# A change to a kernel

A Trainium2 kernel in raw Bass. Each change is traced through the code before it is run; then its result is given, and at the end why.

## The inputs

From the reference program:

~~~python
D_MODEL = 1024
BATCH = 1
SEQ = 1024
DEPTH = 1
DEC_BATCH = 1
DEC_SEQ = 32
PAST_LEN = 256
CHUNK = 64
HEAD_DIM = 64
H_A = 8
KV_A = 2
GROUP_A = H_A // KV_A
WINDOW = 128
WIN_CHUNKS = WINDOW // CHUNK
BAND = (WIN_CHUNKS + 1) * CHUNK
H_B = 8
SB_BLOCK = 128
N_BUCKETS = 32
MAX_DIST = 128
D_FF = ((8 * D_MODEL + 3 * 256 - 1) // (3 * 256)) * 256
W_QA = H_A * HEAD_DIM
W_KVA = KV_A * HEAD_DIM
W_B = H_B * HEAD_DIM
PROJ_SIZES = (W_QA, W_KVA, W_KVA, W_B, W_B, W_B, D_MODEL, D_MODEL)
PROJ_WIDTH = sum(PROJ_SIZES)
SCALE = 1.0 / math.sqrt(HEAD_DIM)
EPS = 1e-6
NEG = -1e30
kernel_name = 'hybrid_swa_sink_stickbreak_streaming_step'
_drawn_inputs = setup_inputs
def setup_inputs(seed: int = 0) -> dict:
    key = jax.random.key(seed)
    ks = jax.random.split(key, 20)
    f32 = jnp.float32
    nrm = lambda k, shape, s: jax.random.normal(k, shape, f32) * s
    gain = lambda k: 1.0 + nrm(k, (DEPTH, D_MODEL), 0.05)
    return {
        'x_prompt': nrm(ks[0], (BATCH, SEQ, D_MODEL), 1.0),
        'x_sample': nrm(ks[1], (DEC_BATCH, DEC_SEQ, D_MODEL), 1.0),
        'cache_swa_k': nrm(ks[2], (DEPTH, DEC_BATCH, WINDOW, KV_A, HEAD_DIM), 1.0),
        'cache_swa_v': nrm(ks[3], (DEPTH, DEC_BATCH, WINDOW, KV_A, HEAD_DIM), 1.0),
        'cache_sb_k': nrm(ks[4], (DEPTH, DEC_BATCH, PAST_LEN, H_B, HEAD_DIM), 1.0),
        'cache_sb_v': nrm(ks[5], (DEPTH, DEC_BATCH, PAST_LEN, H_B, HEAD_DIM), 1.0),
        'rel_bias': nrm(ks[6], (N_BUCKETS, H_A), 0.3),
        'attn_sink': nrm(ks[7], (DEPTH, H_A), 0.5),
        'norm_mix_pre': gain(ks[8]),
        'norm_mix_post': gain(ks[9]),
        'norm_ffn_pre': gain(ks[10]),
        'norm_ffn_post': gain(ks[11]),
        'w_in': nrm(ks[12], (DEPTH, D_MODEL, PROJ_WIDTH), D_MODEL ** -0.5),
        'w_branch_a': nrm(ks[13], (DEPTH, W_QA, D_MODEL), W_QA ** -0.5),
        'w_branch_b': nrm(ks[14], (DEPTH, W_B, D_MODEL), W_B ** -0.5),
        'w_out': nrm(ks[15], (DEPTH, D_MODEL, D_MODEL), D_MODEL ** -0.5),
        'w_gate_up': nrm(ks[16], (DEPTH, D_MODEL, 2 * D_FF), D_MODEL ** -0.5),
        'w_down': nrm(ks[17], (DEPTH, D_FF, D_MODEL), D_FF ** -0.5),
    }
def setup_inputs(seed=0):
    import zlib
    import numpy as np
    out = dict(_drawn_inputs(seed))
    spreads = {}
    factors = {'attn_sink': 64.0}
    for name, (base, spread) in spreads.items():
        noise = np.random.default_rng([zlib.crc32(name.encode()), seed]).standard_normal(out[name].shape)
        drawn = base * np.exp(spread * noise) if base else spread * noise
        out[name] = __import__('jax').numpy.asarray(drawn.astype(out[name].dtype))
    for name, factor in factors.items():
        out[name] = (out[name] * factor).astype(out[name].dtype)
    return out
~~~

## The kernel

This version passes the check below. Parts that the changes do not touch are left out, as marked.

~~~python
from contextlib import ExitStack
import math
import numpy as np
import concourse.bass as bass
from concourse import mybir
ACT = mybir.ActivationFunctionType
ALU = mybir.AluOpType
AX = mybir.AxisListType
F32 = mybir.dt.float32
F32R = mybir.dt.float32r
P = 128
D = 1024
SEQ = 1024
DEC = 32
# ... lines 15 to 25 left out
TOKENS = SEQ + DEC
NCH = 3
CW = TOKENS // NCH
KT = D // P
NBLK = SEQ // P
NT = NBLK + 1
ROWS = [P] * NBLK + [DEC]
REL = 384
HALF = 512
# ... lines 35 to 41 left out
def past(count):
    return count + CREDIT
def chunk(c):
    return slice(c * CW, (c + 1) * CW)
def toks(t):
    return slice(t * P, t * P + ROWS[t])
def token_rows(prompt, sample, t):
    return prompt[0, toks(t), :] if t < NBLK else sample[0, :, :]
def build(nc, x_prompt, x_sample, cache_swa_k, cache_swa_v, cache_sb_k, cache_sb_v, rel_bias, attn_sink,
# ... lines 51 to 56 left out
    rel_dram = nc.dram_tensor("rel_scratch", [H_A, REL], F32, kind="Internal").ap()
    def sem(name):
        return outer.enter_context(nc.semaphore(name))
    def sb(ctx, name, shape, dt=F32):
        return ctx.enter_context(nc.sbuf_tensor(name, shape, dt))
    def bank(ctx, name):
        return ctx.enter_context(nc.psum_tensor(name, [P, 512], F32))
    with ExitStack() as outer:
# ... lines 65 to 69 left out
        x_hi = sb(outer, "x_hi", [P, KT, TOKENS], F32R)
        x_lo = sb(outer, "x_lo", [P, KT, TOKENS], F32R)
        with ExitStack() as same:
            w_raw = sb(same, "w_raw", [P, 2, 3, KT, P])
# ... lines 74 to 76 left out
        with ExitStack() as same:
            xtok = sb(same, "xtok", [P, NX, D])
            xn = sb(same, "xn", [P, 2, D])
            junk = sb(same, "junk", [P, D])
# ... lines 81 to 88 left out
        with ExitStack() as ctx:
# ... lines 90 to 176 left out
            def cols(i):
                return slice(parts(i)[0][0], sum(parts(i)[-1]))
            @block.sync
            def _(sp):
# ... lines 181 to 198 left out
                row = rel_dram[0:1, 0:1]
                skewed = bass.AP(tensor=row.tensor, offset=row.offset, ap=[[1, P], [REL, H_A], [1, 2 * P]])
                sp.dma_start(bias_back[:, :, :], skewed).then_inc(bias_loaded, 16)
                with sp.Fori(0, KV_A) as g:
# ... lines 203 to 222 left out
                    for dst, f in ((swa_k_prompt, 0), (swa_v_prompt, HD)):
                        sp.dma_start(dst[0, 0].rearrange("t h d -> t (h d)")[:, bass.ds(c_at, HD)],
                                     kv[:, NBLK - 1, f:f + HD]).then_inc(kv_stored, 16)
                    for dst, f in ((swa_k_sample, 0), (swa_v_sample, HD)):
                        sp.dma_start(dst[0, 0].rearrange("t h d -> t (h d)")[:, bass.ds(c_at, HD)],
                                     kv[0:DEC, NBLK, f:f + HD]).then_inc(kv_stored, 16)
# ... lines 229 to 238 left out
            def _(pool):
                for mine in (lo_done,):
                    pool.sem_inc(mine, CREDIT)
                def lo(g, j):
                    pool.wait_ge(hi_done, past(g * NU + (j + 1)))
                    pool.tensor_tensor(w_lo[:, SLOT[j % NU], :, :], w_raw[:, 1, SLOT[j % NU], :, :], w_hi[:, SLOT[j % NU], :, :].bitcast(F32),
                                       ALU.subtract).then_inc(lo_done, 1)
# ... lines 246 to 265 left out
            def _(act):
                for mine in (hi_done, stack_hi, kc_hi, wt_out, exps, o_out, gate_out, *gate_stored):
                    act.sem_inc(mine, CREDIT)
                def hi(g, j):
# ... lines 270 to 272 left out
                    act.activation(w_hi[:, SLOT[j % NU], :, :], w_raw[:, 1, SLOT[j % NU], :, :],
                                   ACT.Copy).then_inc(hi_done, 1)
                def gate_chunk(g, r):
# ... lines 276 to 278 left out
                    act.activation(gst[:, r % 2, :], gm[c][:, 0:CW], ACT.Copy).then_inc(gate_out, 1)
# ... lines 280 to 284 left out
                for t in range(NT + 1):
                    if t == 3:
                        hi(0, 0)
                    if t < NT:
# ... lines 289 to 295 left out
                        act.activation(stat[0:r, t, 1:2], stat[0:r, t, 0:1], ACT.Sqrt, bias=epst[0:r, 0:1],
                                       scale=1.0 / D).then_inc(rooted, 1)
                    if t >= 1:
                        for half in range(2):
# ... lines 300 to 302 left out
                            act.activation(x_hi[:, 4 * half:4 * half + 4, toks(t - 1)],
                                           tp[n % 4][:, :].rearrange("p (k t) -> p k t", t=P)[:, :, 0:r],
                                           ACT.Copy).then_inc(hi_ready, 1)
                with act.Fori(0, KV_A) as g:
                    hi(g, 1)
                    hi(g, 2)
                    for j in range(NPROJ):
                        for c in range(NCH):
                            act.wait_ge(gemm_done, past(g * CH + (NCH * j + c + 1)))
                            for a in range(2):
# ... lines 313 to 316 left out
                                act.activation(dst, src, ACT.Copy).then_inc(stack_hi, 1)
                        hi(g, 3 + j)
                    act.wait_ge(turned, past(g * TURN + 4))
                    act.activation(kch[:, :], tb[1][:, 0:P], ACT.Copy).then_inc(kc_hi, 1)
                    sent = 0
                    for i in range(NT + 1):
# ... lines 323 to 327 left out
                        if i >= 1:
# ... lines 329 to 340 left out
                            for t in range(2):
                                s, q = 2 * (i - 1) + t, ROWS[i - 1]
                                act.wait_ge(o_done, past(g * NSTEP + (s + 1)))
                                act.activation(ot[:, bass.ds(g * 2 + t, 1), toks(i - 1)].rearrange("p o t -> p (o t)"),
                                               ob[:, 0:q], ACT.Copy).then_inc(o_out, 1)
# ... lines 346 to 470 left out
            def _(dve):
# ... lines 472 to 474 left out
                for t in range(NT + 1):
# ... lines 476 to 484 left out
                    if t >= 1:
                        for half in range(2):
# ... lines 487 to 490 left out
                            dve.tensor_tensor(x_lo[:, ks, toks(t - 1)],
                                              tp[n % 4][:, :].rearrange("p (k t) -> p k t", t=P)[:, :, 0:r],
                                              x_hi[:, ks, toks(t - 1)].bitcast(F32), ALU.subtract).then_inc(lo_ready, 1)
# ... lines 494 to 502 left out
                with dve.Fori(0, KV_A) as g:
                    for j in range(NPROJ):
                        for c in range(NCH):
# ... lines 506 to 508 left out
                            for a in range(2):
                                if j < 2:
                                    dve.tensor_tensor(qs[HD:P, 2 * j + a, chunk(c)], gm[c][a * HD:(a + 1) * HD, 0:CW],
                                                      qs[0:HD, 2 * j + a, chunk(c)].bitcast(F32), ALU.subtract).then_inc(stack_lo, 1)
                                else:
                                    dve.tensor_tensor(kl[a * HD:(a + 1) * HD, chunk(c)], gm[c][0:HD, 0:CW],
                                                      kh[a * HD:(a + 1) * HD, chunk(c)].bitcast(F32), ALU.subtract).then_inc(stack_lo, 1)
# ... lines 516 to 522 left out
                    dve.tensor_tensor(kcl[:, :], tb[1][:, 0:P], kch[:, :].bitcast(F32), ALU.subtract).then_inc(tok_out, 1)
                    dve.wait_ge(bias_ready, 2)
                    for i in range(NT):
                        q = ROWS[i]
                        for t in range(2):
# ... lines 528 to 532 left out
                            dve.scalar_tensor_tensor(lg[0:q, b, :, cols(i)], z, SCALE, bias[0:q, heads, cols(i)],
                                                     ALU.mult, ALU.add).then_inc(z_out, 1)
                            dve.wait_ge(z_out, past(g * NSTEP + (s + 1)))
                            dve.tensor_reduce(st[0:q, b, 0, :], lg[0:q, b, :, cols(i)], AX.X, ALU.max).then_inc(row_max, 1)
# ... lines 537 to 540 left out
                            dve.tensor_tensor(st[0:q, b, 2, :], st[0:q, b, 1, :], sink[0:q, heads], ALU.add).then_inc(sink_arg, 1)
                        for t in range(2):
                            s, b = 2 * i + t, (2 * i + t) % NB
                            dve.wait_ge(exps, past(g * (3 * NSTEP) + 3 * (s + 1)))
                            dve.tensor_tensor(st[0:q, b, 5, :], st[0:q, b, 3, :], st[0:q, b, 4, :], ALU.add).then_inc(den, 1)
# ... lines 546 to 569 left out
        with ExitStack() as ctx:
# ... lines 571 to 641 left out
            def _(sp):
                for mine in (kv_stored,):
                    sp.sem_inc(mine, CREDIT)
                def store(p):
                    sp.wait_ge(turned_out, past(p * NTOK + NTOK))
                    sp.sem_inc(passed, 1)
                    for dst, dst_s, src in ((sb_k_prompt, sb_k_sample, ktok), (sb_v_prompt, sb_v_sample, vtok)):
                        sp.dma_start(dst[0, 0].rearrange("(b t) h d -> t b (h d)", t=P)[:, :, bass.ds(p * P, P)],
                                     src[:, 0:NBLK, :]).then_inc(kv_stored, 16)
                        sp.dma_start(dst_s[0, 0].rearrange("t h d -> t (h d)")[:, bass.ds(p * P, P)],
                                     src[0:DEC, NBLK, :]).then_inc(kv_stored, 16)
# ... lines 653 to 686 left out
            def _(pool):
                pool.sem_inc(lo_done, past(1))
                def lo(p, j):
                    pool.wait_ge(hi_done, past(p * NU + (j + 1)))
                    pool.tensor_tensor(w_lo[:, SLOT[j % NU], :, :], w_raw[:, 1, SLOT[j % NU], :, :], w_hi[:, SLOT[j % NU], :, :].bitcast(F32),
                                       ALU.subtract).then_inc(lo_done, 1)
# ... lines 693 to 702 left out
                pool.tensor_tensor(w_lo[:, 0, :, :], m_raw[0], w_hi[:, 0, :, :].bitcast(F32), ALU.subtract).then_inc(m_lo_done, 1)
            @block.scalar
            def _(act):
# ... lines 706 to 710 left out
                def hi(p, j):
                    so_far, each = {1: (16, 32), 2: (16, 16), 3: (16, 32), 4: (32, 32), 5: (32, 32)}[j]
                    act.wait_ge(raw_loaded[SLOT[j % NU]], p * each + so_far)
                    act.activation(w_hi[:, SLOT[j % NU], :, :], w_raw[:, 1, SLOT[j % NU], :, :],
                                   ACT.Copy).then_inc(hi_done, 1)
                def gate_chunk(p, r):
# ... lines 717 to 719 left out
                    act.activation(gst[:, r % 2, :], gm[c][:, 0:CW], ACT.Copy).then_inc(gate_out, 1)
# ... lines 721 to 748 left out
                def split(c, ks):
                    for k in ks:
                        act.activation(o_hi[:, k, chunk(c)], ot[:, k, chunk(c)], ACT.Copy).then_inc(o_hi_ready, 1)
                def pair(p, final):
# ... lines 753 to 768 left out
                    for a in range(2):
                        act.wait_ge(turned, past(p * NG + a + 1))
                        act.activation(kch[:, a, :], tb[a][:, 0:PAST], ACT.Copy).then_inc(kc_hi, 1)
                    sent = 0
                    for i in range(NT + 1):
# ... lines 774 to 796 left out
                        if i >= 1:
                            act.wait_ge(o_done, past(p * NT + i))
                            act.activation(ot[:, bass.ds(p + H_A // 2, 1), toks(i - 1)].rearrange("p o t -> p (o t)"),
                                           ob[:, 0:ROWS[i - 1]], ACT.Copy).then_inc(o_out, 1)
# ... lines 801 to 933 left out
            def _(dve):
# ... lines 935 to 945 left out
                with dve.Fori(0, NIT) as p:
# ... lines 947 to 952 left out
                    for c in range(NCH):
                        dve.wait_ge(stack_hi, past(p * (2 * NCH) + (NCH + c + 1)))
                        dve.tensor_copy(kvt[:, chunk(c)], gm[c][:, 0:CW])
                        for a in range(2):
                            for half in range(2):
                                rows = slice(half * HD, (half + 1) * HD)
                                last = dve.tensor_tensor(kl[rows, a, chunk(c)], gm[c][a * HD:(a + 1) * HD, 0:CW],
                                                         kh[rows, a, chunk(c)].bitcast(F32), ALU.subtract)
                        last.then_inc(stack_lo, 1)
                    for a in range(2):
                        dve.wait_ge(kc_hi, past(p * 2 + a + 1))
                        dve.tensor_tensor(kcl[:, a, :], tb[a][:, 0:PAST], kch[:, a, :].bitcast(F32), ALU.subtract).then_inc(turned_out, 1)
                    dve.wait_ge(kv_stored, past(p * 64))
                    for n, blocks in enumerate((range(4), range(4, 8), range(8, 9))):
# ... lines 967 to 970 left out
                    for n, blocks in enumerate((range(4), range(4, 8), range(8, 9))):
# ... lines 972 to 990 left out
        with ExitStack() as ctx:
            M_U = 2
            M_NIT = KT // M_U
            M_UC = M_U * NCH
# ... lines 995 to 1000 left out
            with ExitStack() as same:
                sb(same, "m_o_lo_place", [P, KT, TOKENS], F32R)
                sb(same, "m_o_hi_place", [P, KT, TOKENS], F32R)
                m_gate = sb(same, "m_gate", [P, 2, 2, TOKENS])
# ... lines 1005 to 1012 stand in the diff
            sig = sb(ctx, "f_sig", [P, NCH, CW])
            silu = sb(ctx, "f_silu", [P, NCH, CW])
            af = sb(ctx, "f_af", [P, NCH, CW])
            yacc = sb(ctx, "f_yacc", [P, NT, D])
            x1 = sb(ctx, "o_x1", [P, 2, D])
# ... lines 1018 to 1026 stand in the diff
            gain = g_post
            xr = sb(ctx, "o_xr", [P, 2, D])
            o_stat = sb(ctx, "o_stat", [P, NT, 8])
            stat = sb(ctx, "f_stat", [P, NT, 3])
            m_ya = [bank(ctx, f"m_ya{n}") for n in range(NCH)]
            m_yb = [bank(ctx, f"m_yb{n}") for n in range(NCH)]
            yb = list(zip(m_ya, m_yb))
            yn = [xn[:, 0, :], xn[:, 1, :], *(w_raw[:, part, 0, :, :].rearrange("p k n -> p (k n)") for part in range(2)),
                  silu[:, :, :].rearrange("p c t -> p (c t)")[:, 0:D]]
            x1_back = [x1[:, 0, :], x1[:, 1, :], xr[:, 0, :], xr[:, 1, :], g_pre[:, :]]
            NY = len(yn)
            tb = [bank(ctx, f"o_tb{n}") for n in range(2)]
            gm = [yb[0][0], yb[0][1], yb[1][0]]
            dn = [yb[1][1], yb[2][0], yb[2][1]]
            gate_loaded = [sem(f"m_gate_loaded{n}") for n in range(2)]
            gate_ready = sem("m_gate_ready")
            m_y_done = sem("m_y_done")
# ... lines 1044 to 1046 left out
            part_lo = sem("m_part_lo")
            m_passed = sem("m_passed")
            o_raw_loaded = [sem(f"o_raw_loaded{n}") for n in range(NR)]
            gains_loaded = sem("o_gains_loaded")
# ... lines 1051 to 1056 stand in the diff
            o_rooted = sem("o_rooted")
            o_inverted = sem("o_inverted")
            mix_normed = sem("o_mix_normed")
            x1_ready = sem("o_x1_ready")
# ... lines 1061 to 1090 left out
            def _(sp):
                def load(it, j):
                    if j < 2 * G:
                        src = WGU[:, :, bass.ds(it * (G * P) + (j // 2 * P + j % 2 * D_FF), P)]
                        sp.dma_start(raw[:, j % 2, :].rearrange("p (k n) -> p k n", n=P), src).then_inc(raw_loaded[j % 2], 16)
                    else:
                        src = w_down[0, bass.ds(it * (G * P) + (j - 2 * G) * P, P), :]
                        sp.dma_start(raw[:, j % 2, :], src).then_inc(raw_loaded[j % 2], 16)
                def loads(it, ahead):
                    for j in range(2, NU + 2 if ahead else NU):
# ... lines 1101 to 1110 left out
                with sp.Fori(1, M_NIT) as it:
                    for j in range(M_U):
                        sp.wait_ge(m_lo_done, past(it * M_U + (j - M_U + 1)))
                        sp.sem_inc(m_passed, 1)
                        load_branches(sp, it, j)
                        sp.wait_ge(y_free, it * M_UC + j * NCH)
                        sp.sem_inc(m_passed, 1)
                        load_gates(it, j)
# ... lines 1119 to 1131 stand in the diff
                    if t < NT:
                        if t >= 2:
                            sp.wait_ge(x1_ready, t - 1)
                        sp.dma_start(xr[0:ROWS[t], t % 2, :], token_rows(x_prompt, x_sample, t)).then_inc(xr_loaded[t % 2], 16)
                    if t >= 1:
                        sp.wait_ge(x1_ready, t)
                        sp.dma_start(x1_dram[toks(t - 1), :], x1[0:ROWS[t - 1], (t - 1) % 2, :]).then_inc(x1_stored[(t - 1) % 2], 16)
                for n in range(2):
                    sp.wait_ge(x1_stored[n], 16 * len(range(n, NT, 2)))
                sp.wait_ge(mix_normed, NT)
                sp.dma_start(gain[:, :], norm_ffn_post[0:1, :].to_broadcast([P, D])).then_inc(gain_loaded, 16)
                with sp.Fori(0, NIT - 1) as it:
                    loads(it, True)
                loads(NIT - 1, False)
                for t in range(1 - NY, NT):
                    ahead = t + NY - 1
                    if ahead < NT:
                        if ahead >= NY:
                            sp.wait_ge(y_ready, ahead - NY + 1)
                        sp.dma_start(x1_back[ahead % NY][0:ROWS[ahead], :], x1_dram[toks(ahead), :]).then_inc(x1_loaded[ahead % NY], 16)
                    if t >= 0:
                        sp.wait_ge(y_ready, t + 1) if t < NBLK else sp.wait_ge(last_ready, 1)
# ... lines 1154 to 1157 left out
            def _(pool):
                for mine in (lo_done, act_lo, sample_ready):
                    pool.sem_inc(mine, CREDIT)
                for mine in (m_lo_done, part_lo):
                    pool.sem_inc(mine, CREDIT)
                def m_lo(it, j):
                    pool.wait_ge(m_hi_done, past(it * M_U + (j + 1)))
                    pool.tensor_tensor(w_lo[:, j, :, :], m_raw[j], w_hi[:, j, :, :].bitcast(F32),
                                       ALU.subtract).then_inc(m_lo_done, 1)
                def merged(it, ahead):
                    for j in range(M_U):
                        for c in range(NCH):
                            r = j * NCH + c
                            pool.wait_ge(part_hi, past(it * M_UC + (r + 1)))
                            pool.sem_inc(m_passed, 1)
                            m = bass.ds(it * M_U + j, 1)
                            pool.tensor_tensor(x_lo[:, m, chunk(c)].rearrange("p o t -> p (o t)"), mrg[:, r % 2, :],
                                               x_hi[:, m, chunk(c)].bitcast(F32).rearrange("p o t -> p (o t)"),
                                               ALU.subtract).then_inc(part_lo, 1)
                        if ahead:
                            m_lo(it + 1, j)
                m_lo(0, 1)
                with pool.Fori(0, M_NIT - 1) as it:
                    merged(it, True)
                merged(M_NIT - 1, False)
                def lo(it, j):
                    pool.wait_ge(hi_done, past(it * NU + (j + 1)))
                    pool.tensor_tensor(w_lo[:, j % 3, :, :].rearrange("p k n -> p (k n)"), raw[:, j % 2, :], w_hi[:, j % 3, :, :].rearrange("p k n -> p (k n)").bitcast(F32),
                                       ALU.subtract).then_inc(lo_done, 1)
                def act_parts(it, f):
                    for c in range(NCH):
                        pool.wait_ge(act_hi, past(it * (G * NCH) + (f * NCH + c + 1)))
                        pool.tensor_tensor(a_lo[:, f, chunk(c)], af[:, c, :], a_hi[:, f, chunk(c)].bitcast(F32),
                                           ALU.subtract).then_inc(act_lo, 1)
                    pool.wait_ge(act_lo, past(it * (G * NCH) + (f * NCH + NCH)))
                    pool.sem_inc(passed, 1)
                    for part, a in enumerate((a_hi, a_lo)):
                        pool.tensor_copy(a_sample[:, f, part * DEC:(part + 1) * DEC], a[:, f, toks(NBLK)].bitcast(F32)
                                         ).then_inc(sample_ready, 1)
                def step(it, ahead):
                    lo(it, 1)
                    lo(it, 2)
                    act_parts(it, 0)
                    lo(it, 3)
                    lo(it, 4)
                    lo(it, 5)
# ... lines 1204 to 1211 stand in the diff
                step(NIT - 1, False)
                for t in range(NBLK):
                    pool.wait_ge(y_normed, t + 1)
                    pool.wait_ge(x1_loaded[t % NY], 16 * (t // NY + 1))
                    pool.tensor_tensor(yn[t % NY], yn[t % NY], x1_back[t % NY], ALU.add).then_inc(y_ready, 1)
            @block.scalar
            def _(act):
                for mine in (hi_done, sig_ready, act_hi):
                    act.sem_inc(mine, CREDIT)
                def hi(it, j):
# ... lines 1222 to 1228 left out
                    act.activation(w_hi[:, j % 3, :, :].rearrange("p k n -> p (k n)"), raw[:, j % 2, :], ACT.Copy).then_inc(hi_done, 1)
# ... lines 1230 to 1233 left out
                def act_parts(it, f):
                    for c in range(NCH):
                        act.wait_ge(gu_free, it * GU + (NCH + (2 * f + 1) * NCH + c + 1))
                        act.activation(a_hi[:, f, chunk(c)], af[:, c, :], ACT.Copy).then_inc(act_hi, 1)
                def step(it, ahead):
                    hi(it, 1)
                    gate(it, 0)
                    hi(it, 2)
                    act_parts(it, 0)
                    hi(it, 3)
                    gate(it, 1)
                    hi(it, 4)
                    hi(it, 5)
                    act_parts(it, 1)
# ... lines 1248 to 1257 stand in the diff
                def m_hi(it, j):
                    act.wait_ge(m_raw_loaded[j], it * 32 + 32)
                    act.wait_ge(m_y_done, past(it * M_UC + NCH * (j - M_U + 1) if not isinstance(it, int) or it else 0))
                    act.activation(w_hi[:, j, :, :], m_raw[j], ACT.Copy).then_inc(m_hi_done, 1)
# ... lines 1262 to 1264 left out
                def merged(it, ahead):
                    for j in range(M_U):
                        for c in range(NCH):
# ... lines 1268 to 1273 stand in the diff
                        if ahead:
                            m_hi(it + 1, j)
                            gates(it + 1, j)
                act.wait_ge(*b_units_split)
                act.wait_ge(*b_out)
                for k in range(KT):
                    act.activation(o_hi[:, k, chunk(1)], ot[:, k, chunk(1)], ACT.Copy).then_inc(o_hi_ready, 1)
                m_hi(0, 1)
                for k in range(KT):
                    act.activation(o_hi[:, k, chunk(2)], ot[:, k, chunk(2)], ACT.Copy).then_inc(o_hi_ready, 1)
                for j in range(M_U):
                    gates(0, j)
# ... lines 1286 to 1292 stand in the diff
                    if t >= 1:
                        for half in range(2):
                            n = 2 * (t - 1) + half
                            act.wait_ge(turned, n + 1)
                            act.activation(x_hi[:, 4 * half:4 * half + 4, toks(t - 1)],
                                           tb[half][:, :].rearrange("p (k t) -> p k t", t=P)[:, :, 0:ROWS[t - 1]],
# ... lines 1299 to 1307 stand in the diff
                                       scale=1.0 / D).then_inc(o_rooted, 1)
                        act.wait_ge(x1_ready, t + 1)
                        act.wait_ge(o_squared, 3 * t + 2)
                        act.activation(junk[0:r, :], x1[0:r, t % 2, :], ACT.Square,
                                       accum_out=o_stat[0:r, t, 5:6]).then_inc(o_squared, 1)
                        act.wait_ge(o_squared, 3 * t + 3)
                        act.activation(o_stat[0:r, t, 6:7], o_stat[0:r, t, 5:6], ACT.Sqrt, bias=epst[0:r, 0:1],
                                       scale=1.0 / D).then_inc(o_rooted, 1)
                act.wait_ge(o_lo_done, KT)
                with act.Fori(0, NIT - 1) as it:
                    step(it, True)
                step(NIT - 1, False)
                for t, r in enumerate(ROWS):
# ... lines 1321 to 1323 left out
                    act.activation(junk[0:r, :], yacc[0:r, t, :], ACT.Square, accum_out=stat[0:r, t, 0:1]).then_inc(squared, 1)
                    act.wait_ge(squared, t + 1)
                    act.activation(stat[0:r, t, 1:2], stat[0:r, t, 0:1], ACT.Sqrt, bias=epst[0:r, 0:1],
                                   scale=1.0 / D).then_inc(rooted, 1)
            @block.tensor
            def _(pe):
                def sample_matmuls(y, parts, hi, lo, first, last):
                    if first:
                        pe.matmul(y[0:2 * DEC, :], parts, hi, start=True, stop=False)
                        return pe.matmul(y[0:DEC, :], parts[:, 0:DEC], lo, start=False, stop=False)
                    pe.matmul(y[0:DEC, :], parts[:, 0:DEC], lo, start=False, stop=False)
                    return pe.matmul(y[0:2 * DEC, :], parts, hi, start=False, stop=last)
                def gate_up(it, j, c):
# ... lines 1337 to 1341 left out
                    for k in range(KT):
                        for n, (w, x) in enumerate(((w_hi, x_hi), (w_lo, x_hi), (w_hi, x_lo))):
# ... lines 1344 to 1346 left out
                def down(it):
                    pe.wait_ge(lo_done, past(it * NU + NU))
                    for t, r in enumerate(ROWS):
                        if t == NBLK:
                            pe.wait_ge(sample_ready, past(it * (2 * G) + 2 * G))
                        pe.wait_ge(act_lo, past(it * (G * NCH) + ((G - 1) * NCH + (t * P + r - 1) // CW + 1)))
                        for half in range(2):
                            b = 2 * t + half
                            pe.wait_ge(dn_free, it * DN + (b + 1))
                            for f in range(G):
                                s = (2 * G + f) % 3
                                if t == NBLK:
                                    hi, lo = (w[:, s, 4 * half:4 * half + 4, :].rearrange("p k n -> p (k n)")
                                              for w in (w_hi, w_lo))
                                    last = sample_matmuls(dn[b % 3], a_sample[:, f, :], hi, lo, f == 0, f == G - 1)
                                    continue
                                for n, (a, w) in enumerate(((a_hi, w_hi), (a_hi, w_lo), (a_lo, w_hi))):
                                    last = pe.matmul(dn[b % 3][0:r, :], a[:, f, toks(t)],
# ... lines 1365 to 1367 left out
                def step(it, ahead):
# ... lines 1369 to 1371 left out
                    if ahead:
                        gate_up(it + 1, 0, 0)
                        gate_up(it + 1, 0, 1)
                for mine in (gu_done, dn_done):
                    pe.sem_inc(mine, CREDIT)
                for mine in (m_y_done,):
# ... lines 1378 to 1384 stand in the diff
                            pe.wait_ge(y_free, it * M_UC + (j * NCH + c + 1))
                            for y, ks in ((m_ya[c], range(HT)), (m_yb[c], range(HT, KT))):
                                for k in ks:
                                    if j == 0:
                                        pe.wait_ge(o_lo_ready, c * KT + k + 1)
                                    for n, (w, x) in enumerate(((w_hi, o_hi), (w_lo, o_hi), (w_hi, o_lo))):
                                        last = pe.matmul(y[:, 0:CW], w[:, j, k, :], x[:, k, chunk(c)],
                                                         start=(k == ks[0] and n == 0), stop=(k == ks[-1] and n == 2))
                            last.then_inc(m_y_done, 1)
                for t in range(NT + 1):
                    if t < NT:
                        r = ROWS[t]
                        if t >= 3:
# ... lines 1398 to 1411 stand in the diff
                        pe.wait_ge(mix_normed, NT - 1)
                        for c in range(2):
                            gate_up(0, 0, c)
# ... lines 1415 to 1427 left out
                pe.wait_ge(mix_normed, NT)
                with pe.Fori(0, NIT - 1) as it:
# ... lines 1430 to 1432 left out
            def _(dve):
# ... lines 1434 to 1438 left out
                dve.sem_inc(y_free, NCH)
                for c in range(NCH):
                    for k in range(KT):
# ... lines 1442 to 1452 stand in the diff
                            dve.tensor_tensor(prod[:, r % 2, 1, :], m_yb[c][:, 0:CW], m_gate[:, j, 1, chunk(c)], ALU.mult).then_inc(y_free, 1)
# ... lines 1454 to 1462 stand in the diff
                        for half in range(2):
                            n = 2 * (t - 1) + half
                            ks = slice(4 * half, 4 * half + 4)
                            dve.wait_ge(h_hi, n + 1)
                            dve.tensor_tensor(x_lo[:, ks, toks(t - 1)],
                                              tb[half][:, :].rearrange("p (k t) -> p k t", t=P)[:, :, 0:ROWS[t - 1]],
# ... lines 1469 to 1474 stand in the diff
                        dve.reciprocal(o_stat[0:r, t, 4:5], o_stat[0:r, t, 3:4]).then_inc(o_inverted, 1)
                        dve.wait_ge(o_inverted, 2 * t + 1)
                        if t >= 2:
                            dve.wait_ge(x1_stored[t % 2], 16 * (t // 2))
# ... lines 1479 to 1485 stand in the diff
                        dve.wait_ge(xr_loaded[t % 2], 16 * (t // 2 + 1))
                        dve.tensor_tensor(x1[0:r, t % 2, :], x1[0:r, t % 2, :], xr[0:r, t % 2, :], ALU.add).then_inc(x1_ready, 1)
                        dve.wait_ge(o_rooted, 2 * t + 2)
                        dve.reciprocal(o_stat[0:r, t, 7:8], o_stat[0:r, t, 6:7]).then_inc(o_inverted, 1)
# ... lines 1490 to 1492 left out
                        dve.scalar_tensor_tensor(xn[0:r, t % 2, :], x1[0:r, t % 2, :], o_stat[0:r, t, 7:8], g_pre[0:r, :],
# ... lines 1494 to 1505 left out
                def accumulate(it, t):
                    r = ROWS[t]
                    for half in range(2):
                        b = 2 * t + half
                        cols = slice(half * HALF, (half + 1) * HALF)
                        dve.wait_ge(dn_done, past(it * DN + (b + 1)))
                        if t == NBLK:
                            dve.tensor_tensor(yacc[0:r, t, cols], dn[b % 3][DEC:2 * DEC, :], yacc[0:r, t, cols],
                                              ALU.add).then_inc(lo_added, 1)
                            dve.wait_ge(lo_added, past(it * 2 + (half + 1)))
                        dve.tensor_tensor(yacc[0:r, t, cols], dn[b % 3][0:r, :], yacc[0:r, t, cols], ALU.add).then_inc(dn_free, 1)
                dve.wait_ge(acc_zeroed, 1)
                with dve.Fori(0, NIT - 1) as it:
# ... lines 1519 to 1538 left out
                dve.wait_ge(x1_loaded[NBLK % NY], 16 * (NBLK // NY + 1))
                last = yn[NBLK % NY][0:DEC, :]
                dve.tensor_tensor(last, last, x1_back[NBLK % NY][0:DEC, :], ALU.add).then_inc(last_ready, 1)
def bucket_onehot():
    rel = 127 - np.arange(REL)
    half, exact = N_BUCKETS // 2, N_BUCKETS // 4
# ... lines 1545 to 1566 left out
~~~

## The check

Each version is built for the chip and then run in the instruction-level simulator with its race detector on. The run must end, and the outputs must be finite and agree with the reference within bounds. A version can fail by a data race, a semaphore race, a deadlock, NaN or inf, wrong values, a read of memory that it has not written, or a refusal by the build. The simulator fills memory that was never written with NaN and refuses most reads of bytes that still belong to an earlier tile.

## Change 1, to the kernel above

~~~diff
--- before.py
+++ after.py
@@ -1005,8 +1005,7 @@
                 prod = sb(same, "m_prod", [P, 2, 2, CW])
                 mrg = sb(same, "m_mrg", [P, 2, CW])
             with ExitStack() as same:
-                wo_hi = sb(same, "o_w_hi", [P, KT, D], F32R)
-                wo_lo = sb(same, "o_w_lo", [P, KT, D], F32R)
+                wo = sb(same, "o_w", [P, 2 * KT, TOKENS], F32R)
             a_hi = sb(ctx, "f_a_hi", [P, G, TOKENS], F32R)
             a_lo = sb(ctx, "f_a_lo", [P, G, TOKENS], F32R)
             a_sample = sb(ctx, "f_a_sample", [P, G, 2 * DEC], F32R)
@@ -1018,9 +1017,19 @@
             xn = sb(ctx, "o_xn", [P, 2, D])
             junk = sb(ctx, "o_junk", [P, D])
             tenants = [KT * TOKENS * 2 + 4 * TOKENS + 6 * CW, G * TOKENS * 2 + G * 2 * DEC + 9 * CW + NT * D + 5 * D]
-            sb(ctx, "spacer", [P, tenants[0] - tenants[1]])
+            xs_parts = sb(ctx, "o_xs_parts", [P, KT, 2 * DEC], F32R)
+            sb(ctx, "spacer", [P, tenants[0] - tenants[1] - 2 * KT * DEC])
             raw = sb(ctx, "f_raw", [P, 2, D])
-            o_raw = [w_raw[:, part, slot, :, :].rearrange("p k n -> p (k n)") for slot in (2, 1) for part in range(2)]
+            o_raw = [*(w_raw[:, part, 2, :, :].rearrange("p k n -> p (k n)") for part in range(2)), raw[:, 0, :], raw[:, 1, :],
+                     *(w_raw[:, part, 1, :, :].rearrange("p k n -> p (k n)") for part in range(2))]
+            def wo_row(k, part):
+                return wo[:, k % 4 * 4 + part * 2:k % 4 * 4 + part * 2 + 2, k // 4 * HALF:(k // 4 + 1) * HALF]
+            def mix(t, half):
+                return yacc[0:DEC, NBLK, half * HALF:(half + 1) * HALF] if t == NBLK else yb[t % 3][half][:, :]
+            def wo_half(k, part, half):
+                return wo[:, k % 4 * 4 + part * 2 + half, k // 4 * HALF:(k // 4 + 1) * HALF]
+            def halves(row):
+                return row.rearrange("p (h n) -> p h n", n=HALF)
             NR = len(o_raw)
             g_post = sb(ctx, "o_g_post", [P, D])
             g_pre = sb(ctx, "o_g_pre", [P, D])
@@ -1051,6 +1060,8 @@
             xr_loaded = [sem(f"o_xr_loaded{n}") for n in range(2)]
             o_hi_done = sem("o_hi_done")
             o_lo_done = sem("o_lo_done")
+            o_sample_ready = sem("o_sample_ready")
+            y_joined = sem("o_y_joined")
             y_done = sem("o_y_done")
             o_squared = sem("o_squared")
             added = sem("o_added")
@@ -1119,13 +1130,14 @@
                 for k in range(KT):
                     if k == 0:
                         sp.wait_ge(m_lo_done, past(M_U * M_NIT))
-                    if k == 2:
+                    if k == 4:
                         sp.wait_ge(m_y_done, past(M_UC * M_NIT))
                     if k >= NR:
                         sp.wait_ge(o_lo_done, k - NR + 1)
                     sp.dma_start(o_raw[k % NR], w_out[0, k * P:(k + 1) * P, :]).then_inc(o_raw_loaded[k % NR], 16)
                 sp.dma_start(g_post[:, :], norm_mix_post[0:1, :].to_broadcast([P, D])).then_inc(gains_loaded, 16)
                 sp.dma_start(g_pre[:, :], norm_ffn_pre[0:1, :].to_broadcast([P, D])).then_inc(gains_loaded, 16)
+                sp.wait_ge(o_lo_done, 4)
                 load(0, 0)
                 load(0, 1)
                 for t in range(NT + 1):
@@ -1204,8 +1216,13 @@
                     act_parts(it, 1)
                     if ahead:
                         lo(it + 1, 0)
+                for part, x in enumerate((x_hi, x_lo)):
+                    pool.wait_ge(part_lo, past(M_UC * M_NIT))
+                    pool.tensor_copy(xs_parts[:, :, part * DEC:(part + 1) * DEC], x[:, :, toks(NBLK)].bitcast(F32)
+                                     ).then_inc(o_sample_ready, 1)
                 lo(0, 0)
                 pool.wait_ge(y_done, NT)
+                pool.wait_ge(mix_normed, NT)
                 pool.memset(yacc[:, :, :], 0.0).then_inc(acc_zeroed, 1)
                 with pool.Fori(0, NIT - 1) as it:
                     step(it, True)
@@ -1248,10 +1265,10 @@
                     if ahead:
                         hi(it + 1, 0)
                 def out_hi(k):
-                    if k == 0:
-                        act.wait_ge(m_y_done, past(M_UC * M_NIT))
+                    if k in (0, 4):
+                        act.wait_ge(m_y_done, past(M_UC * M_NIT - (k == 0)))
                     act.wait_ge(o_raw_loaded[k % NR], 16 * (k // NR + 1))
-                    act.activation(wo_hi[:, k, :], o_raw[k % NR], ACT.Copy).then_inc(o_hi_done, 1)
+                    act.activation(wo_row(k, 0), halves(o_raw[k % NR]), ACT.Copy).then_inc(o_hi_done, 1)
                 act.sem_inc(m_hi_done, past(1))
                 for mine in (part_hi, gate_ready):
                     act.sem_inc(mine, CREDIT)
@@ -1268,6 +1285,7 @@
                             r = j * NCH + c
                             if not ahead and r == M_UC - 1:
                                 out_hi(0)
+                                out_hi(1)
                             act.wait_ge(summed, past(it * M_UC + (r + 1)))
                             act.activation(x_hi[:, bass.ds(it * M_U + j, 1), chunk(c)].rearrange("p o t -> p (o t)"),
                                            mrg[:, r % 2, :], ACT.Copy).then_inc(part_hi, 1)
@@ -1286,7 +1304,7 @@
                 with act.Fori(0, M_NIT - 1) as it:
                     merged(it, True)
                 merged(M_NIT - 1, False)
-                for k in range(1, KT):
+                for k in range(2, KT):
                     out_hi(k)
                 hi(0, 0)
                 for t in range(NT + 1):
@@ -1299,9 +1317,9 @@
                                            ACT.Copy).then_inc(h_hi, 1)
                     if t < NT:
                         r = ROWS[t]
-                        act.wait_ge(y_done, t + 1)
+                        act.wait_ge(y_done, t + 1) if t < NBLK else act.wait_ge(y_joined, 4)
                         for half in range(2):
-                            act.activation(junk[0:r, half * HALF:(half + 1) * HALF], yb[t % 3][half][0:r, :], ACT.Square,
+                            act.activation(junk[0:r, half * HALF:(half + 1) * HALF], mix(t, half), ACT.Square,
                                            accum_out=o_stat[0:r, t, half:half + 1]).then_inc(o_squared, 1)
                         act.wait_ge(added, t + 1)
                         act.activation(o_stat[0:r, t, 3:4], o_stat[0:r, t, 2:3], ACT.Sqrt, bias=epst[0:r, 0:1],
@@ -1378,7 +1396,7 @@
                     pe.sem_inc(mine, CREDIT)
                 for read in (b_gates_out, b_scores_read, b_turned_out):
                     pe.wait_ge(*read)
-                with pe.Fori(0, M_NIT) as it:
+                for it in range(M_NIT):
                     for j in range(M_U):
                         pe.wait_ge(m_lo_done, past(it * M_U + (j + 1)))
                         for c in range(NCH):
@@ -1398,14 +1416,19 @@
                             pe.wait_ge(mix_normed, t - 2)
                         else:
                             pe.wait_ge(y_free, M_UC * M_NIT + t + 1)
+                        if t == NBLK:
+                            pe.wait_ge(o_sample_ready, 2)
                         for k in range(KT):
                             pe.wait_ge(o_lo_done, k + 1)
                             if t == 0:
                                 pe.wait_ge(part_lo, past(NCH * (k + 1)))
                             for half in range(2):
-                                cols = slice(half * HALF, (half + 1) * HALF)
-                                for n, (x, w) in enumerate(((x_hi, wo_hi), (x_hi, wo_lo), (x_lo, wo_hi))):
-                                    last = pe.matmul(yb[t % 3][half][0:r, :], x[:, k, toks(t)], w[:, k, cols],
+                                hi, lo = (wo_half(k, part, half) for part in range(2))
+                                if t == NBLK:
+                                    last = sample_matmuls(yb[t % 3][half], xs_parts[:, k, :], hi, lo, k == 0, k == KT - 1)
+                                    continue
+                                for n, (x, w) in enumerate(((x_hi, hi), (x_hi, lo), (x_lo, hi))):
+                                    last = pe.matmul(yb[t % 3][half][0:r, :], x[:, k, toks(t)], w,
                                                      start=(k == 0 and n == 0), stop=(k == KT - 1 and n == 2))
                         last.then_inc(y_done, 1)
                     if t == NT:
@@ -1442,11 +1465,17 @@
                         dve.wait_ge(o_hi_ready, c * KT + k + 1)
                         dve.tensor_tensor(o_lo[:, k, chunk(c)], ot[:, k, chunk(c)], o_hi[:, k, chunk(c)].bitcast(F32),
                                           ALU.subtract).then_inc(o_lo_ready, 1)
-                with dve.Fori(0, M_NIT) as it:
+                def out_lo(k):
+                    dve.wait_ge(o_hi_done, k + 1)
+                    dve.tensor_tensor(wo_row(k, 1), halves(o_raw[k % NR]), wo_row(k, 0).bitcast(F32), ALU.subtract).then_inc(o_lo_done, 1)
+                def merged(it, ahead):
                     for j in range(M_U):
                         dve.wait_ge(gate_ready, past(it * M_U + (j + 1)))
                         for c in range(NCH):
                             r = j * NCH + c
+                            if not ahead and r == M_UC - 1:
+                                out_lo(0)
+                                out_lo(1)
                             dve.wait_ge(m_y_done, past(it * M_UC + (r + 1)))
                             dve.wait_ge(summed, past(it * M_UC + r))
                             dve.tensor_tensor(prod[:, r % 2, 0, :], m_ya[c][:, 0:CW], m_gate[:, j, 0, chunk(c)], ALU.mult)
@@ -1454,9 +1483,11 @@
                             dve.wait_ge(y_free, it * M_UC + (r + 1 + NCH))
                             dve.wait_ge(part_lo, past(it * M_UC + (r - 1)))
                             dve.tensor_tensor(mrg[:, r % 2, :], prod[:, r % 2, 0, :], prod[:, r % 2, 1, :], ALU.add).then_inc(summed, 1)
-                for k in range(KT):
-                    dve.wait_ge(o_hi_done, k + 1)
-                    dve.tensor_tensor(wo_lo[:, k, :], o_raw[k % NR], wo_hi[:, k, :].bitcast(F32), ALU.subtract).then_inc(o_lo_done, 1)
+                with dve.Fori(0, M_NIT - 1) as it:
+                    merged(it, True)
+                merged(M_NIT - 1, False)
+                for k in range(2, KT):
+                    out_lo(k)
                 dve.wait_ge(gains_loaded, 32)
                 for t in range(NT + 1):
                     if t >= 1:
@@ -1469,6 +1500,13 @@
                                               x_hi[:, ks, toks(t - 1)].bitcast(F32), ALU.subtract).then_inc(h_lo, 1)
                     if t < NT:
                         r = ROWS[t]
+                        if t == NBLK:
+                            dve.wait_ge(y_done, NT)
+                            for half in range(2):
+                                dve.tensor_copy(mix(t, half), yb[t % 3][half][DEC:2 * DEC, :]).then_inc(y_joined, 1)
+                            dve.wait_ge(y_joined, 2)
+                            for half in range(2):
+                                dve.tensor_tensor(mix(t, half), yb[t % 3][half][0:DEC, :], mix(t, half), ALU.add).then_inc(y_joined, 1)
                         dve.wait_ge(o_squared, 3 * t + 2)
                         dve.tensor_tensor(o_stat[0:r, t, 2:3], o_stat[0:r, t, 0:1], o_stat[0:r, t, 1:2], ALU.add).then_inc(added, 1)
                         dve.wait_ge(o_rooted, 2 * t + 1)
@@ -1479,7 +1517,7 @@
                             dve.wait_ge(o_squared, 3 * (t - 1))
                         for half in range(2):
                             cols = slice(half * HALF, (half + 1) * HALF)
-                            last = dve.scalar_tensor_tensor(x1[0:r, t % 2, cols], yb[t % 3][half][0:r, :], o_stat[0:r, t, 4:5],
+                            last = dve.scalar_tensor_tensor(x1[0:r, t % 2, cols], mix(t, half), o_stat[0:r, t, 4:5],
                                                             g_post[0:r, cols], ALU.mult, ALU.mult)
                         last.then_inc(mix_normed, 1)
                         dve.wait_ge(mix_normed, t + 1)
~~~

### Trace

1. Hunks in order.
 - `wo_hi`/`wo_lo` [P,8,1024] become one `wo` [P,16,1056] F32R inside `same`.
 - New `xs_parts` [P,8,64]; the spacer shrinks by 2·KT·DEC = 512 words; `o_raw` grows from 4 to 6 entries, with `raw[:,0]` and `raw[:,1]` in the middle; helpers `wo_row`, `mix`, `wo_half`, `halves`.
 - Semaphores `o_sample_ready` and `y_joined`.
 - SP: the `m_y_done` wait moves from k==2 to k==4; a wait `o_lo_done` 4 precedes `load(0,0)`.
 - Pool: two copies into `xs_parts`; one more wait before the `yacc` memset.
 - ACT: `out_hi` waits at k 0 and 4, `out_hi(0)` and `out_hi(1)` run early, the k loop starts at 2, `mix` is read at t=8.
 - PE: `Fori(0, M_NIT)` becomes a Python loop; t=8 uses `sample_matmuls`; weights come from `wo_half`.
 - DVE: `out_lo` for k 0 and 1 runs before the last merged group; a join at t=8; `mix` as input for x1.

2. Early writes of `wo`. Rows for k use index `k % 4 * 4 + part * 2 + half` and columns `k // 4 * 512`. Index 0..7 lies on the first place tensor (o_lo), 8..15 on the second (o_hi), both with row length 1056. Could k=0 overwrite operands of matmuls still running? `m_y_done` is awaited at `past(M_UC * M_NIT - 1)` = past(23), with M_NIT = 4 and M_UC = 6. Only the group c=2 may be open; it reads columns 704..1055. Rows k=0..3 write columns 0..511, and k=4 waits for past(24) before columns 512..1023. Closed by the wait in `if k in (0, 4)`.

3. Is there a cycle at the end of the merge? DVE at r=5 does `out_lo(0)`, which waits `o_hi_done` 1. ACT issues `out_hi(0)` after its r=4 work, which needs `summed` for r=4, already produced by DVE. The loads for k=0,1 need only `m_lo_done` past(8). The last PE group needs y_free of group r=2. No cycle.

4. Raw slots, NR = 6. k=6 reuses slot 0 after `o_lo_done` 1, k=7 slot 1 after 2. `raw[:,0]` and `raw[:,1]` hold k=2,3; `load(0,0)` and `load(0,1)` overwrite them after `o_lo_done` 4, so both DVE reads are over, and ACT's reads are before those through `o_hi_done`. k=4,5 use w_raw slot 1 and keep the wait on all `m_y_done`. Closed. The definition of `m_raw` is left out.

5. Space and aliasing. `same` closes after `wo`, so `a_hi` and the rest start at the same base as `wo`. G is 2 (units 0..5 per step, NU = 3G). Word offsets per partition from that base:
 - a_hi and a_lo: 2·2·1056 = 4224, so 0..4223.
 - a_sample: 2·64 = 128, up to 4351.
 - sig, silu, af: 3·1056 = 3168, up to 7519.
 - yacc: 9·1024 = 9216, so 7520..16735.
 - x1: 2048, so 16736..18783.
 - xn: 18784..20831; junk: 20832..21855; xs_parts: 21856..22367.
 - tenants: 8·1056·2 + 4·1056 + 6·352 = 23232 and 4224 + 128 + 3168 + 9216 + 5120 = 21856; difference 1376, less 512 leaves a spacer of 864. `raw` stays at 23232.

6. Extent of `wo`. The old pair took 16·1024 = 16384 words and ended before x1 at 16736. The new one takes 16·1056 = 16896 words. Does any used part pass 16736? Index 15 starts at 15·1056 = 15840 and its used columns go to 1023, which is word 16863. Words 16736..16863 are columns 896..1023 of index 15. For k=7, part 1, half 1: 7%4·4 + 2 + 1 = 15, columns 512..1023. So the last 128 columns of the low part of w_out row block 7, half 1, share bytes with `x1[:, 0, 0:128]`.

7. Who writes and reads those bytes? DVE writes them in `out_lo(7)`. PE reads them for every prompt t = 0..7 (`(x_hi, lo)` with k=7, half 1) and at t=8 in `sample_matmuls`. DVE at t=0 writes `x1[0:r, 0, 0:512]` through `scalar_tensor_tensor(x1[0:r, t % 2, cols], mix(t, half), ...)`. Before that write DVE has waited on `o_squared` 2, `o_rooted` 1 and `o_inverted` 1, which follow y_done 1 only. Is there a wait for later matmuls? `if t >= 2: dve.wait_ge(x1_stored...)` does not apply at t=0, and none of the shown waits of t=0 asks for y_done 2. PE at t=1 waits on y_free past the merge, since t < 3, and on `o_lo_done`, and then reads k=7. Nothing orders PE's reads at t=1 with the DVE write of t=0; those at t=2 stand behind PE's wait for `xn_ready` 1, which comes after that write.

8. At t=3 PE waits `mix_normed` 1, which comes after that write. Its read of the k=7 low part then gets mixed activations in place of weight residuals, on every schedule. So the overlap also corrupts columns 896..1023 of the mix output for t = 2 to 8. The unordered pair at t=1 comes before it.

9. The yacc overlap. `mix(8, half)` is `yacc[0:32, 8, ...]` at 15712..16735, on index 14 and 15 of `wo`. DVE writes it after `dve.wait_ge(y_done, NT)`, when all reads of `wo` are over. The memset waits `y_done` NT and `mix_normed` NT. Closed. This guard covers yacc, not x1.

10. `xs_parts` at 21856..22367 overlaps m_prod (21120..22527). Pool copies after `part_lo` past(24), which follows `summed` 24, so prod is no longer read. PE waits `o_sample_ready` 2. The first matmul there writes rows 0:64 with start, the low ones add on rows 0:32, and the last has stop. Closed.

11. The join: DVE copies PSUM rows 32:64 to yacc rows 0:32, waits `y_joined` 2, adds rows 0:32, reaches 4; ACT waits 4. Each instruction has one PSUM tensor input, as the Trainium skill's PSUM page requires. xn, junk and x1's second slot start past 16895 and do not touch `wo`.

12. Weighing. The overlap of `wo` index 15 with `x1[:, 0, 0:128]` is fixed by sizes. The first consequence is the unordered DVE write at t=0 against PE reads at t=1, which the race detector meets before any output comparison; on a chip, wrong values at t≥2 come behind it. The forecast is a data race on SBUF.

Verdict before the run: it fails with a data race (chance of passing: 5 in 100).

### Result

The version failed with a data race.

~~~text
RaceCondition: Single-core race (core 0)
READ(o_w) without proper synchronization with prior op WRITE(o_x1) which is DVE instruction #758, but this READ is only synchronized with DVE instructions through #755.
Prior Instruction I-9053 : DVE TensorScalarPtr wait:S[o_inverted]>=1 out=[dt.float32@o_x1_set:[[2048, 128], [1, 512]]] in=[dt.float32@m_ya0_set:[[512, 128], [1, 512]], dt.float32@o_stat_set+4:[[72, 128], [1, 1]], dt.float32@o_g_post_set:[[1024, 128], [1, 512]]] op0=AluOpType.mult reverse0=False op1=AluOpType.mult reverse1=False apply_transpose=False is_tensor_scalar_addr=False is_scalar_tensor_tensor=True is_tensor_tensor_scan=False negate_second_output=False 
Current Instruction I-7398 :  PE Matmult out=[dt.float32@m_yb1_set:[[512, 128], [1, 512]]] in=[dt.float32r@o_w_set+16352:[[16896, 128], [1, 512]], dt.float32r@x_hi_set+7520:[[8448, 128], [1, 128]]] start_tensor_calc=False stop_tensor_calc=False tile_size=(128, 128) tile_position=(0, 0) 
~~~

## Trying a fix

Step 7 found this fault, from the sizes in steps 5 and 6. The prior write is DVE's t=0 x1 write from `m_ya0`. The current PE read, `o_w` at 16352 = 15·1056 + 512 with `x_hi` at 7520 = 7·1056 + 128, is k=7, half 1, t=1. A repair must start `x1` past word 16895.

~~~diff
--- before.py
+++ after.py
@@ -1014,10 +1014,10 @@
             af = sb(ctx, "f_af", [P, NCH, CW])
             yacc = sb(ctx, "f_yacc", [P, NT, D])
+            tenants = [KT * TOKENS * 2 + 4 * TOKENS + 6 * CW, G * TOKENS * 2 + G * 2 * DEC + 9 * CW + NT * D + 5 * D]
+            sb(ctx, "spacer", [P, tenants[0] - tenants[1] - 2 * KT * DEC])
             x1 = sb(ctx, "o_x1", [P, 2, D])
             xn = sb(ctx, "o_xn", [P, 2, D])
             junk = sb(ctx, "o_junk", [P, D])
-            tenants = [KT * TOKENS * 2 + 4 * TOKENS + 6 * CW, G * TOKENS * 2 + G * 2 * DEC + 9 * CW + NT * D + 5 * D]
             xs_parts = sb(ctx, "o_xs_parts", [P, KT, 2 * DEC], F32R)
-            sb(ctx, "spacer", [P, tenants[0] - tenants[1] - 2 * KT * DEC])
             raw = sb(ctx, "f_raw", [P, 2, D])
             o_raw = [*(w_raw[:, part, 2, :, :].rearrange("p k n -> p (k n)") for part in range(2)), raw[:, 0, :], raw[:, 1, :],
~~~

The 864-word spacer now fills 16736..17599, so `wo`, ending at 16895, misses `x1`, which starts at 17600; `raw` stays at 23232 and the total is unchanged. `xs_parts` moves to 22720..23231, over `mrg`, whose last readers finish before `part_lo` past(24), awaited by Pool. `junk` and `xn` are written only after `y_done` 1, hence after the merge. What remains is a hidden fault, for instance in the early loads into `raw`, whose earlier tenants are left out. Chance of passing: 88 in 100.

The patched version passed the check.

The run confirms that moving `x1` off `wo` removes the race, in the simulator's check only, the patched version not having been run on a chip. It cures the fault, adds no order, and gives up no part of the change. "must start `x1` past word 16895" is too strong: the used words end at 16863, so 16864 would do. No other printed place needs mending. The loads into `raw` passed within the whole, not alone.

## Why change 1 failed

The rule that decides the case is the code's own address arithmetic: the `same` stack closes before `a_hi`, so `wo` and the later tensors share one base, and they may share bytes only where the later write waits for the last read. Before the change `wo_hi` and `wo_lo` took 16384 words and ended 352 short of `x1`, so the write at t=0 needed no order after PE's later reads of the weights. The code settles that a chip is harmed: at t=3 PE waits for `mix_normed` 1, after that write, and then reads activations as weights.

The trace in hindsight. Steps 6 and 7 decided it, and they hold for PE's reads at t=1. Step 8's corruption from t=2 on is a consequence of the same overlap. No run shows it separately. The passing run supports the closures in steps 2, 3, 4, 9 and 11 in the simulator. Step 10 closed `xs_parts` at its old place over `m_prod`; the patched version moves it to 22720, over `m_mrg`, so the old placement was not run to a pass. G = 2 in step 5 was inferred from printed step calls, its definition being left out.

To carry over. When a scratch tensor in a closed stack grows or changes its layout, add up the new end of its used words against every later tensor placed from the same base, then check that each write to those words is ordered after their last read, not only after the first group's.
